# A change to a kernel

A Trainium2 kernel in Tile. Each change is traced through the code before it is run; then its result is given, and at the end why.

## The inputs

From the reference program:

~~~python
D_MODEL = 1024
BATCH = 1
SEQ = 256
DEPTH = 2
D_MIX = D_MODEL
SSD_INNER = D_MIX // 2
SSD_HEAD_DIM = 64
SSD_HEADS = SSD_INNER // SSD_HEAD_DIM
SSD_GROUPS = 2
SSD_STATE = 128
SSD_CONV = 4
SSD_CHUNK = 128
SSD_XBC = SSD_INNER + 2 * SSD_GROUPS * SSD_STATE
POOL_WIDTH = D_MIX // 4
POOL_GROUPS = 4
POOL_GROUP_DIM = POOL_WIDTH // POOL_GROUPS
ATTN_WIDTH = D_MIX - SSD_INNER - POOL_WIDTH
ATTN_HEAD_DIM = 64
ATTN_HEADS = ATTN_WIDTH // ATTN_HEAD_DIM
ROPE_DIM = ATTN_HEAD_DIM // 4
ROPE_THETA = 500000.0
MOBA_BLOCK = 256
MOBA_TOPK = 3
MOBA_QCHUNK = 64
D_FF = 2816
RMS_EPS = 1e-6
OFF_Z = 0
OFF_XBC = OFF_Z + SSD_INNER
OFF_DT = OFF_XBC + SSD_XBC
OFF_POOL = OFF_DT + SSD_HEADS
OFF_Q = OFF_POOL + POOL_WIDTH
OFF_K = OFF_Q + ATTN_WIDTH
OFF_V = OFF_K + ATTN_WIDTH
IN_COLS = OFF_V + ATTN_WIDTH
GRID_W = 64
CTX_LEN = 256
HEAD_DIM = 64
N_HEADS_A = 8
N_KV_A = 2
N_HEADS_B = 8
N_KV_B = 2
G_A = N_HEADS_A // N_KV_A
G_B = N_HEADS_B // N_KV_B
QA = N_HEADS_A * HEAD_DIM
def setup_inputs(seed=0):
    out = dict(first_inputs(seed))
    for name, value in second_inputs(seed + 1).items():
        if name != "x":
            out[name + "_2"] = value
    return out
def setup_inputs(seed=0):
    import zlib
    import numpy as np
    out = dict(_drawn_inputs(seed))
    spreads = {}
    factors = {'conv_b': 4.274,
     'ctx_2': 6.201,
     'ada_b_2': 4.182,
     'norm1_g_2': 3.318,
     'norm2_g_2': 3.616,
     'qnorm_a_2': 8.0,
     'knorm_a_2': 8.0,
     'qnorm_b_2': 8.0,
     'knorm_b_2': 8.0,
     'sink_b_2': 8.0}
    for name, (base, spread) in spreads.items():
        noise = np.random.default_rng([zlib.crc32(name.encode()), seed]).standard_normal(out[name].shape)
        drawn = base * np.exp(spread * noise) if base else spread * noise
        out[name] = jnp.asarray(drawn.astype(out[name].dtype))
    for name, factor in factors.items():
        out[name] = (out[name] * factor).astype(out[name].dtype)
    return out
~~~

## The kernel

This version passes the check below. Parts that the changes do not touch are left out, as marked.

~~~python
from contextlib import ExitStack
import numpy as np
import concourse.bass as bass
import concourse.tile as tile
from concourse import mybir
from concourse._compat import with_exitstack
F32 = mybir.dt.float32
F32R = mybir.dt.float32r
BF16 = mybir.dt.bfloat16
I32 = mybir.dt.int32
AF = mybir.ActivationFunctionType
OP = mybir.AluOpType
AX = mybir.AxisListType
PSUM = bass.MemoryType.PSUM
T = 256
D = 1024
DFF = 2816
DFE = 3584
NE = 8
EPS = 1e-6
NEG = -1e30
RAW_BUFS = 5
WT_BUFS = 7
HOT = 30
CAP = 3
STEPS = 99
ACC_BUFS = 5
MOE_AHEAD = 5
TAIL = 7
def _cols(*ranges):
    return np.concatenate([np.arange(a, b) for a, b in ranges])
def _chunked(name, idx, n_k, widths):
    out, c0 = [], 0
    for w in widths:
        nk = 2048 // w
        out.append([(name, idx, k0, nk, c0, w, None) for k0 in range(0, n_k, nk)])
        c0 += w
    return out
def _ff(gate, up, down, idx, dff):
    n = dff // 512
    widths = [512] * n + ([dff - 512 * n] if dff % 512 else [])
    out = []
    for a, b in zip(_chunked(gate, idx, 8, widths), _chunked(up, idx, 8, widths)):
        out += a + b
    out += _chunked(down, idx, dff // 128, [1024])[0]
    return out
_MIX_COLS = [_cols((1800, 2312)), _cols((1544, 1800), (2312, 2568)), _cols((512, 1024)), _cols((1024, 1536)),
             _cols((0, 512))]
_ATT_COLS = [_cols((512, 640), (1280, 1408), (640, 768), (1408, 1536)), _cols((0, 512)), _cols((768, 1280))]
_CONV_COLS = [_cols((1024, 1536)), _cols((2048, 2560)), _cols((0, 512))] + list(_cols(*[r for i in range(4, 8) for r in (
    (1024 + 128 * i, 1152 + 128 * i), (2048 + 128 * i, 2176 + 128 * i), (128 * i, 128 * i + 128))]).reshape(3, 512))
_OUT_K = [4, 6, 0, 2]
_ADA = [(0, 1, 0), (0, 0, 0), (0, 1, 1), (0, 0, 1), (0, 2, 0), (0, 4, 0), (0, 3, 0), (0, 5, 0),
        (1, 1, 0), (1, 0, 0), (1, 2, 0), (1, 4, 0), (1, 3, 0), (1, 5, 0)]
def _by_cols(name, idx, col_lists):
    return [(name, idx, k0, 4, 0, 512, c) for c in col_lists for k0 in (0, 4)]
# ... lines 57 to 66 left out
    for ff, tiles in block1:
        n = share.pop(0) if ff else 0
        at = [4 + i * (20 if share else 17) // n for i in range(n)]
# ... lines 70 to 83 left out
def _fill(dst, inputs, t):
    name, idx, k0, nk, c0, w, cols = t
    m = inputs[name][idx]
    if name == "attn_w_out_2":
        m = m.reshape(2, 2, 4, 64, D).transpose(0, 2, 1, 3, 4).reshape(D, D)
    m = m[k0 * 128:(k0 + nk) * 128]
    m = m[:, c0:c0 + w] if cols is None else m[:, cols]
    dst.reshape(128, nk, w)[...] = m.reshape(nk, 128, w).transpose(1, 0, 2)
def _pp(v):
    return np.moveaxis(v.reshape(-1, 128), 0, 1)
# ... lines 94 to 111 left out
def _pack_rows(i):
    return {
        "ff1_post0": i["ff1_norm_post"][0], "ff1_post1": i["ff1_norm_post"][1],
        "mix_post0": i["mix_norm_post"][0], "mix_post1": i["mix_norm_post"][1],
        "ff2_post0": i["ff2_norm_post"][0], "ff2_post1": i["ff2_norm_post"][1],
        "n1_0": i["norm1_g_2"][0], "n1_1": i["norm1_g_2"][1],
        "n2_0": i["norm2_g_2"][0], "n2_1": i["norm2_g_2"][1],
        **{f"ada_b{l}{v}": i["ada_b_2"][l][1024 * v:1024 * v + 1024] for l in range(2) for v in range(6)},
    }
def _pack_small(i):
    return {
        "dt_bias0": i["dt_bias"][0], "dt_bias1": i["dt_bias"][1],
        "a_log0": i["a_log"][0], "a_log1": i["a_log"][1],
        "d_skip0": i["d_skip"][0], "d_skip1": i["d_skip"][1],
        "qa": i["qnorm_a_2"][0], "qb": i["qnorm_b_2"][0],
        "ka": i["knorm_a_2"][0], "kb": i["knorm_b_2"][0],
        "sink": i["sink_b_2"][0],
    }
# ... lines 130 to 162 left out
    def whole(parts):
        return {k: np.ascontiguousarray(v, dtype=f) for k, v in parts.items()}
    return whole(out), whole(moe), band.reshape(128, 1088), tri
def _offsets(parts):
    out, o = {}, 0
    for k, v in parts.items():
        w = v.shape[-1]
        out[k] = (o, o + w)
        o += w
    return out
class _Weights:
    def __init__(self, nc, raw_pool, wt_pool, dram, kinds, on_ada=None, start=0):
        self.nc, self.raw_pool, self.wt_pool, self.dram, self.kinds = nc, raw_pool, wt_pool, dram, kinds
        self.on_ada = on_ada
        self.raw, self.parts = {}, []
        self.n_dma = self.n_split = start
        self.half = 0
        self.live = 0
    def load(self, upto):
        while self.n_dma < min(upto, len(self.kinds)):
            t = self.raw_pool.tile([128, 2048], F32, name="raw")
            self.nc.sync.dma_start(t, self.dram[self.n_dma])
            self.raw[self.n_dma] = t
            self.n_dma += 1
    def pump(self, n=1, cap=CAP):
        nc = self.nc
        while n and self.n_split < len(self.kinds):
# ... lines 190 to 196 left out
            else:
                src = raw[:, 1024 * self.half:1024 * self.half + 1024]
                hi = self.wt_pool.tile([128, 1024], F32R, name="whi")
                lo = self.wt_pool.tile([128, 1024], F32R, name="wlo")
# ... lines 201 to 211 left out
    def take(self, w):
        if not self.parts:
            self.pump(cap=WT_BUFS)
        hi, lo = self.parts.pop(0)
        k = 1024 // w
        return hi.rearrange("p (k n) -> p k n", k=k), lo.rearrange("p (k n) -> p k n", k=k)
    def done(self, n=1):
        self.live -= n
@with_exitstack
def decoder_kernel(ctx: ExitStack, tc: tile.TileContext, x, start, ctx_in, weights, pp, rows, small, cc, cm, band, tri, out,
                   kinds, offs, stop=None):
    nc = tc.nc
    V, S, G, PE = nc.vector, nc.scalar, nc.gpsimd, nc.tensor
    const = ctx.enter_context(tc.tile_pool(name="const", bufs=1))
    rawp = ctx.enter_context(tc.tile_pool(name="rawp", bufs=RAW_BUFS))
    wtp = ctx.enter_context(tc.tile_pool(name="wtp", bufs=WT_BUFS))
    keep = ctx.enter_context(tc.tile_pool(name="keep", bufs=1))
    nrm = ctx.enter_context(tc.tile_pool(name="nrm", bufs=1))
    acc = ctx.enter_context(tc.tile_pool(name="acc", bufs=ACC_BUFS, space=PSUM))
    tps = ctx.enter_context(tc.tile_pool(name="tps", bufs=8 - ACC_BUFS, space=PSUM))
    drm = ctx.enter_context(tc.tile_pool(name="drm", bufs=1, space=bass.MemoryType.DRAM))
    h = [keep.tile([128, D], F32, name=f"h{t}") for t in range(2)]
    nc.sync.dma_start(h[0], x[0:128])
    st0 = const.tile([128, 136], F32, name="st0")
    nc.sync.dma_start(st0, start)
    ident = st0[:, 0:128]
    cct = const.tile([128, cc.shape[1]], F32, name="cct")
    ppt = const.tile([128, pp.shape[1]], F32, name="ppt")
    smt = const.tile([128, small.shape[1]], F32, name="smt")
    def P(name):
        a, b = offs["pp"][name]
        return ppt[:, a:b]
    def C(name):
        a, b = offs["cc"][name]
        return cct[:, a:b]
    def SM(name):
        a, b = offs["small"][name]
        return smt[:, a:b]
    half = const.tile([128, 8], F32, name="half")
    V.memset(half, -0.5)
    owners, n_banks = [None] * ACC_BUFS, 0
    def bank(name="acc"):
        nonlocal n_banks
        own = owners[n_banks % ACC_BUFS]
        if own is not None:
            owners[n_banks % ACC_BUFS] = None
            drain(*own)
        t = acc.tile([128, 512], F32, name=name, tag="acc")
        number[id(t)] = n_banks, t
        n_banks += 1
        return t
    number = {}
    def reads(g, tiles, stage=None):
        for t in tiles:
            owners[number.pop(id(t))[0] % ACC_BUFS] = g, stage
        return g
    def tbank(name="tp"):
        return tps.tile([128, 512], F32, name=name, tag="tp")
    def r32(a):
        return a.bitcast(F32)
    def mm3(o, ah, al, bh, bl, start, stop):
        PE.matmul(o, ah, bh, start=start, stop=False)
        PE.matmul(o, ah, bl, start=False, stop=False)
        PE.matmul(o, al, bh, start=False, stop=stop)
    bg = []
    stages = {}
    def advance(g):
        try:
            with tc.high_priority(HOT) if g in fin and HOT else ExitStack():
                next(g)
            stages[g] += 1
            return True
        except StopIteration:
            bg.remove(g)
            del stages[g]
            return False
    def tick(n=1, pump=1):
        for _ in range(n):
            for _ in range(STEPS):
                if bg:
                    advance(bg[0])
            W.pump(pump)
    def add(g):
        bg.append(g)
        stages[g] = 0
        return g
    def drain(g=None, stage=None):
        if g is not None and g not in stages:
            return
        while bg:
            first = bg[0]
            while not (first is g and stage is not None and stages[g] >= stage):
                if not advance(first):
                    break
            if first is g:
                break
    scratch = drm.tile([14, D], F32, name="scratch")
    ada = {"n": 0, "k": 0, "acc": None, "pool": None}
    sil = const.tile([128, 16], F32, name="sil")
    def ada_finish(n, a):
        l, v, _ = _ADA[n]
        pool = ada["pool"]
        b = pool.tile([64, 512], F32, name="adab", tag="adab")
# ... lines 315 to 317 left out
        if v in (1, 4):
            g = pool.tile([64, 512], F32, name="adag", tag="adag")
# ... lines 320 to 337 left out
    def on_ada(raw):
        k = ada["k"]
        if k == 0:
            if ada["open"] is not None:
                drain(ada["open"])
            ada["acc"] = ada["pool"].tile([128, D], F32, name="adaacc", tag="adaacc")
        a = ada["acc"]
# ... lines 345 to 356 left out
    W = _Weights(nc, rawp, wtp, weights, kinds, on_ada)
    masks = const.tile([128, 4, 128], F32R, name="masks")
# ... lines 359 to 365 left out
    def square(a, ss, scale):
        w = a.shape[-1]
        junk = nrm.tile([128, 512], BF16, name="junk", tag="junk")
        S.activation(junk[:, :w], a, AF.Square, scale=scale, accum_out=ss)
    def root(ss, eps, n=1):
        r = nrm.tile([128, 2], F32, name="rs", tag="rs", bufs=4)
        if n == 2:
            V.tensor_scalar(r[:, 0:1], ss[:, 0:1], ss[:, 1:2], eps, OP.add, OP.add)
        else:
            V.tensor_scalar(r[:, 0:1], ss[:, 0:1], eps, None, OP.add)
        G.tensor_tensor(r[:, 1:2], r[:, 0:1], half[:, 0:1], OP.pow)
        return r[:, 1:2]
    def sums():
        return nrm.tile([128, 2], F32, name="ss", tag="ss", bufs=4)
    def turned(xn, xh, xl, t, gain, bias=None):
        for q in range(2):
# ... lines 382 to 393 left out
            else:
                m = nrm.tile([128, 4, 128], F32, name="mod", tag="nt", bufs=2)
# ... lines 396 to 401 left out
    def pre_norm(t, xT, gain, bias=None, src=None, ss=None):
        if src is not None:
            xn = nrm.tile([128, D], F32, name="xn", tag="xn")
# ... lines 405 to 413 left out
        if src is None:
            xn = nrm.tile([128, D], F32, name="xn", tag="xn")
# ... lines 416 to 418 left out
    def residual(t, ps, row, factor=None):
# ... lines 420 to 428 left out
        for j in range(2):
            sl = slice(512 * j, 512 * j + 512)
            m = nrm.tile([128, 512], F32, name="nt", tag="nt", bufs=2)
# ... lines 432 to 441 left out
    def new_xT():
        return tuple(keep.tile([128, 2, 8, 128], F32R, name=n, tag=n) for n in ("xh", "xl"))
    def then(row, factor, gain=None, bias=None, nxt=None):
        new = []
        def next_xT():
            nonlocal xT
            if not new:
                new.append(new_xT())
                xT = new[0]
            return xT
        def finish(t, ps):
            ss = yield from residual(t, ps, row, factor)
            if gain is not None:
                yield from pre_norm(t, next_xT, gain, bias, ss=ss)
            if nxt is not None:
                yield from nxt(t, ss)
        return finish
    def load_row(src, name="row"):
        r = keep.tile([128, D], F32, name=name, tag="row")
        nc.sync.dma_start(r, src.partition_broadcast(128))
        return r
    def row_of(name):
        return rows[offs["rows"][name]]
    def mul_tok(o, x_, k0, w, t, first, last):
        xh, xl = x_
        wh, wl = w
        nk = wh.shape[1]
        for k in range(nk):
            mm3(o, xh[:, t, k0 + k], xl[:, t, k0 + k], wh[:, k], wl[:, k], first and k == 0, last and k == nk - 1)
    def chunk_tok(x_, w, after=None):
        nk = 1024 // w
        ps = [bank() for _ in range(2)]
        for i in range(8 // nk):
            wt = W.take(w)
            for t in range(2):
                mul_tok(ps[t][:, :w], x_, i * nk, wt, t, i == 0, (i + 1) * nk == 8)
                if t == 1:
                    W.done()
                tick()
        return ps
    def pair_head(widths, free_a=True, after_a=None):
        drain(fin[0])
        x_ = xT
        wa, wb = widths
# ... lines 486 to 490 left out
        for t in range(2):
            if t == 1:
                drain(fin[1])
            pa[t] = bank()
            for i in range(na):
# ... lines 496 to 518 left out
    def out_tok(y_, ktiles, n_tail, finish, ready=None):
# ... lines 520 to 522 left out
        def part(i, wt, t):
            for j in range(2):
                js = slice(512 * j, 512 * j + 512)
                mm3(ps[t][j], yh[:, t, ktiles[i]], yl[:, t, ktiles[i]], wt[0][:, 0, js], wt[1][:, 0, js],
                    i == 0, i == n - 1)
        for i in range(n - n_tail):
            if ready and i in ready:
                drain(ready[i])
            wt = W.take(1024)
            for t in range(2):
# ... lines 533 to 535 left out
                tick()
        drain()
        tail = []
        for t in range(2):
# ... lines 540 to 547 left out
    def phase(name, side=None):
        return tc.tile_pool(name=name, bufs=1, side=side, reuse_waits="tile")
    def ff(dff, finish, mid=None):
        nkt = dff // 128
        with phase("hid", "right") as hp, ExitStack() as es:
            hh = hp.tile([128, 2, nkt, 128], F32R, name="hh")
            hl = hp.tile([128, 2, nkt, 128], F32R, name="hl")
            if mid is None:
                ada["pool"] = es.enter_context(phase("adp"))
            with phase("ffp") as fp:
                if mid is not None:
                    ada["pool"] = fp
                hidden_tok(nkt, hh, hl, dff, fp)
                drain()
            if mid is not None:
                mid()
            out_tok((hh, hl), list(range(nkt)), TAIL, finish)
    def hidden_tok(nkt, hh, hl, dff, fp):
        def gates(g, w, a):
            for t in range(2):
                s = fp.tile([128, 512], F32, name="act", tag="act", bufs=4)
                S.activation(s[:, :w], g[t][:, :w], AF.Tanh, scale=0.5)
                a.append(s)
            yield
            for t in range(2):
                V.scalar_tensor_tensor(a[t][:, :w], a[t][:, :w], 1.0, g[t][:, :w], OP.add, OP.mult)
        def hidden(u, w, a):
            for t in range(2):
                V.scalar_tensor_tensor(a[t][:, :w], a[t][:, :w], 0.5, u[t][:, :w], OP.mult, OP.mult)
            yield
        def turn(a, w, k0):
            yield
            n = w // 128
            for t in range(2):
                tp = tbank()
                for j in range(n):
                    PE.transpose(tp[:, 128 * j:128 * j + 128], a[t][:, 128 * j:128 * j + 128], ident)
                tv = tp[:, :w].rearrange("p (k n) -> p k n", k=n)
                o = hh[:, t, k0:k0 + n]
                S.activation(o, tv, AF.Copy)
                V.tensor_sub(hl[:, t, k0:k0 + n], tv, r32(o))
                yield
# ... lines 590 to 603 left out
    def dump(tiles):
        drain()
        for t, a in enumerate(tiles):
            nc.sync.dma_start(out[t * 128:(t + 1) * 128], a)
    def mixer(l, finish):
        nonlocal xT
        with phase("mix") as mp:
            bnd = mp.tile([128, 4, 272], F32, name="bnd")
            nc.sync.dma_start(bnd, band.rearrange("p (g n) -> p g n", g=4))
            yh = mp.tile([128, 2, 8, 128], F32R, name="yh")
            yl = mp.tile([128, 2, 8, 128], F32R, name="yl")
# ... lines 615 to 617 left out
            for t in range(2):
                a = mp.tile([128, 8, 64], F32, name="qk", tag=f"qk{t}")
                S.activation(a, pq[t].rearrange("p (h d) -> p h d", h=8), AF.Copy)
                qk.append(a)
            for t in range(2):
                a = mp.tile([128, 512], F32, name="uv", tag=f"uv{t}")
                S.activation(a, pu[t], AF.Copy)
                uv.append(a)
            def rope():
                for t in range(2):
                    a = qk[t]
                    u = mp.tile([128, 2, 8, 16], F32, name="ro", tag="ro")
                    for i, tab in enumerate(("rope1c", "rope1s")):
                        V.tensor_tensor(u[:, i], a[:, :, 0:16],
                                        C(tab)[:, None, 16 * t:16 * t + 16].to_broadcast([128, 8, 16]), OP.mult)
                    V.tensor_add(a[:, :, 0:8], u[:, 0, :, 0:8], u[:, 1, :, 8:16])
                    V.tensor_add(a[:, :, 8:16], u[:, 0, :, 8:16], u[:, 1, :, 0:8])
                    yield
            def small_weights():
                V.tensor_scalar(cw[:, 0:32], P(f"conv_w{l}"), 0.5, None, OP.mult)
                V.tensor_scalar(cw[:, 32:40], P(f"conv_b{l}"), 0.5, None, OP.mult)
                wd = P(f"w_dt{l}").rearrange("p (k n) -> p k n", k=8)
                V.tensor_copy(wdh, wd)
                V.tensor_sub(wdl, wd, r32(wdh))
                S.activation(an, SM(f"a_log{l}"), AF.Exp)
                V.tensor_scalar(an, an, -1.0, None, OP.mult)
                yield
            cw = mp.tile([128, 40], F32, name="cw")
            wdh = mp.tile([128, 8, 8], F32R, name="wdh")
            wdl = mp.tile([128, 8, 8], F32R, name="wdl")
            an = mp.tile([128, 8], F32, name="an")
            add(small_weights())
            g_rope = add(rope())
            def conv(xp, cv, c):
# ... lines 652 to 659 left out
                th = nrm.tile([128, 4, T], F32, name="th", tag="xn")
# ... lines 661 to 664 left out
            def project_conv(c):
                wts = []
                xp = mp.tile([128, 4, T + 3], F32, name="xp", tag="xp", bufs=2)
                G.memset(xp[:, :, 0:3], 0.0)
                cv = mp.tile([128, 4, T], F32, name="cv", tag=f"cv{c}")
# ... lines 670 to 684 left out
            cx, g_cx = project_conv(0)
            drain(g_rope)
            qkT = mp.tile([128, 4, T], F32, name="qkT", tag="qkT")
            for t in range(2):
# ... lines 689 to 694 left out
            dt = mp.tile([128, 16], F32, name="dt")
            sp = mp.tile([128, 5, 16], F32, name="sp")
            am = mp.tile([128, 16], F32, name="am")
            dT = mp.tile([8, T], F32, name="dT")
# ... lines 699 to 703 left out
            def scores(t):
                nk = 128 * (t + 1)
                banks = [bank() for _ in range(2)]
                views = [ps.rearrange("p (j n) -> p j n", j=2)[:, :, 0:nk] for ps in banks]
                late = masks[:, 2 - t:3].rearrange("p a n -> p (a n)")
                for v in views:
                    PE.matmul(v, identr, late[:, None, :].to_broadcast([128, 2, nk]), start=True, stop=False)
                for hd in range(4):
                    b = 64 * (hd % 2)
                    PE.matmul(views[hd % 2][:, hd // 2], qkT[b:b + 64, hd // 2, 128 * t:128 * t + 128],
                              qkT[b:b + 64, 2 + hd // 2, 0:nk], start=False, stop=hd >= 2, tile_position=(b, 0))
                return views, banks
            def softmax(t, banks):
                nk = 128 * (t + 1)
                if t == 0:
                    p = mp.tile([128, 4, nk], F32, name="p", tag="qk0")
                else:
                    p = nrm.tile([128, 4, nk], F32, name="p", tag="xn")
                pa.append(p)
                mx = mp.tile([128, 4], F32, name="mx", tag="mx", bufs=2)
                sm = mp.tile([128, 4], F32, name="sm", tag="sm", bufs=2)
                for hp in range(2):
                    V.tensor_reduce(mx[:, hp:hp + 3:2], banks[hp], axis=AX.X, op=OP.max)
                V.tensor_scalar(mx, mx, -0.125, None, OP.mult)
                yield
                for hd in range(4):
                    S.activation(p[:, hd], banks[hd % 2][:, hd // 2], AF.Exp, scale=0.125, bias=mx[:, hd:hd + 1],
                                 accum_out=sm[:, hd:hd + 1])
                yield
# ... lines 733 to 755 left out
            sc = [scores(t) for t in range(2)]
            drain(g_cx)
            pa = []
            for t in range(2):
                reads(add(softmax(t, sc[t][0])), sc[t][1], 2)
            def pool():
# ... lines 762 to 771 left out
                mT = nrm.tile([128, 512], F32, name="mT", tag="nt", bufs=2)
# ... lines 773 to 789 left out
            acs = mp.tile([128, 32], F32, name="acs")
            nac = mp.tile([128, 16], F32, name="nac")
            dec = mp.tile([128, 8], F32, name="dec")
            eac = mp.tile([128, 8], F32, name="eac")
            seg = []
            def decays():
# ... lines 796 to 806 left out
                for t in range(2):
                    sg = mp.tile([128, 8, 128], F32, name="seg", tag="xp", bufs=2)
# ... lines 809 to 821 left out
            xdt = [mp.tile([128, 8, 64], F32, name="xdt", tag=f"xdt{t}") for t in range(2)]
            dx = [mp.tile([128, 8, 64], F32, name="dx", tag=f"dx{t}") for t in range(2)]
            bt = mp.tile([128, 2, 128], F32, name="bt")
            dsk = SM(f"d_skip{l}")
            def by_tokens(t):
                tp = tbank()
                for j in range(4):
                    PE.transpose(tp[:, 128 * j:128 * j + 128], cx[:, j, 128 * t:128 * t + 128], ident)
                tv = tp.rearrange("p (h d) -> p h d", h=8)
                V.tensor_tensor(xdt[t], tv, dt[:, 8 * t:8 * t + 8, None].to_broadcast([128, 8, 64]), OP.mult)
                V.tensor_tensor(dx[t], tv, dsk[:, :, None].to_broadcast([128, 8, 64]), OP.mult)
            def within(t):
                ps = tbank()
                for g in range(2):
                    PE.matmul(ps[:, 128 * g:128 * g + 128], cbc[:, g, 128 * t:128 * t + 128],
                              cbc[:, 2 + g, 128 * t:128 * t + 128], start=True, stop=True)
                for g in range(2):
                    V.tensor_tensor(seg[t][:, 4 * g:4 * g + 4], seg[t][:, 4 * g:4 * g + 4],
                                    ps[:, None, 128 * g:128 * g + 128].to_broadcast([128, 4, 128]), OP.mult)
# ... lines 841 to 843 left out
            def turn_p():
                for kt in range(2):
                    a = mp.tile([128, 4, 128 * (2 - kt)], F32, name="pT", tag=("qkT", "qk1")[kt])
                    for t in range(kt, 2):
                        tp = tbank()
                        for hd in range(4):
                            PE.transpose(tp[:, 128 * hd:128 * hd + 128], pa[t][:, hd, 128 * kt:128 * kt + 128], ident)
                        S.activation(a[:, :, 128 * (t - kt):128 * (t - kt) + 128],
                                     tp.rearrange("p (h n) -> p h n", h=4), AF.Copy)
                        yield
                    pT.append(a)
# ... lines 855 to 877 left out
            for t in range(2):
                a = mp.tile([128, 512], F32, name="sz", tag=f"sz{t}")
# ... lines 880 to 882 left out
            def ssd():
# ... lines 884 to 892 left out
                xdd = nrm.tile([128, 8, 64], F32, name="xdd", tag="nt", bufs=2)
# ... lines 894 to 902 left out
                stt = nrm.tile([128, 512], F32, name="stt", tag="nt", bufs=2)
# ... lines 904 to 909 left out
                yo = nrm.tile([128, 8, 64], F32, name="yo", tag="nt", bufs=2)
# ... lines 911 to 916 left out
            def y_diag(t):
                ps = tbank()
                for hd in range(8):
                    PE.matmul(ps[:, 64 * hd:64 * hd + 64], seg[t][:, hd], xdt[t][:, hd], start=True, stop=True)
                V.tensor_add(dx[t], dx[t], ps.rearrange("p (h d) -> p h d", h=8))
            def gate(t):
# ... lines 923 to 940 left out
                yield
            drain(g_dec)
            drain(g_cbc)
            add(turn_p())
            g_val = add(values())
            add(ssd())
            row = load_row(row_of(f"mix_post{l}"))
            drain(g_pool)
            out_tok((yh, yl), [4, 5, 6, 7, 0, 1, 2, 3], 7, finish(row), ready={2: g_val})
    colv = const.tile([128, 8, 8], F32, name="colv")
    def load_cols():
        for j, n in enumerate((0, 1, 2, 3, 5, 6, 8, 9)):
            nc.sync.dma_start(colv[:, j], scratch[n].rearrange("(k p) -> p k", p=128))
    early = ExitStack()
    ctxT = []
    def context():
        cp = early.enter_context(phase("ctxp"))
        ctxT.extend((cp, [cp.tile([128, 2, 8, 128], F32R, name=n, tag=n) for n in ("wide_h", "wide_l")]))
        for t in range(2):
            add(pre_norm(t, lambda: ctxT[1], colv[:, 2], colv[:, 3], src=ctx_in[128 * t:128 * t + 128]))
        drain()
    def attention(finish):
        with phase("att") as ap:
            tab = keep.tile([128, 8, 2, 64], F32, name="tab", tag="row")
            kk = [[ap.tile([128, 512], F32R, name=f"kk{m}{i}") for i in range(2)] for m in range(2)]
            qq = [[ap.tile([128, 4, T], F32R, name=f"qq{m}{i}") for i in range(2)] for m in range(2)]
            vt = ap.tile([128, 4, 256], F32, name="vt")
            def tables():
                for i, (g, r) in enumerate([(g, r) for g in ("qa", "ka", "qb", "kb") for r in ("rope2c", "rope2s")]):
                    V.tensor_tensor(tab[:, i], C(r).rearrange("p (t d) -> p t d", t=2),
                                    SM(g)[:, None, :].to_broadcast([128, 2, 64]), OP.mult)
                    if i % 4 == 3:
                        yield
            def squares(ps, nh, scale, eps):
                w = 64 * nh
                sq = nrm.tile([128, 512], F32, name="hsq", tag="nt", bufs=2)
                S.activation(sq[:, :w], ps, AF.Square, scale=scale)
                ms = ap.tile([128, 2, 8], F32, name="hms", tag="hms", bufs=6)
                V.tensor_reduce(ms[:, 0, :nh], sq[:, :w].rearrange("p (h d) -> p h d", h=nh), axis=AX.X, op=OP.add)
                V.tensor_scalar(ms[:, 0, :nh], ms[:, 0, :nh], eps, None, OP.add)
                G.tensor_tensor(ms[:, 1, :nh], ms[:, 0, :nh], half[:, :nh], OP.pow)
                return ms[:, 1, :nh]
            def keys(ps, kt, t):
                S.activation(vt[:, kt], ps[:, 256:512], AF.Copy)
                r = squares(ps[:, 0:256], 4, 0.125, EPS)
                yield
                a = ap.tile([128, 4, 64], F32, name="ka", tag="ka")
                V.tensor_tensor(a, ps[:, 0:256].rearrange("p (h d) -> p h d", h=4),
                                r[:, :, None].to_broadcast([128, 4, 64]), OP.mult)
                a4 = a.rearrange("p (m h) d -> p m h d", m=2)
                if t is None:
                    for m in range(2):
                        V.tensor_tensor(a4[:, m], a4[:, m], SM(("ka", "kb")[m])[:, None, :].to_broadcast([128, 2, 64]),
                                        OP.mult)
                else:
                    tabs = tab.rearrange("p (m x) t d -> p m x t d", m=2)
                    ct, st = (tabs[:, :, i, t][:, :, None, :].to_broadcast([128, 2, 2, 64]) for i in (2, 3))
                    u = nrm.tile([128, 2, 2, 64], F32, name="ru", tag="nt", bufs=2)
                    V.tensor_tensor(u, a4, st, OP.mult)
                    V.tensor_tensor(a4, a4, ct, OP.mult)
                    for i in range(2):
                        V.tensor_add(a4[:, :, :, i::2], a4[:, :, :, i::2], u[:, :, :, 1 - i::2])
                yield
                tp = tbank()
                for m in range(2):
                    PE.transpose(tp[:, 128 * m:128 * m + 128], a[:, 2 * m:2 * m + 2].rearrange("p h d -> p (h d)"), ident)
                for m in range(2):
                    S.activation(kk[m][0][:, 128 * kt:128 * kt + 128], tp[:, 128 * m:128 * m + 128], AF.Copy)
                for m in range(2):
                    V.tensor_sub(kk[m][1][:, 128 * kt:128 * kt + 128], tp[:, 128 * m:128 * m + 128],
                                 r32(kk[m][0][:, 128 * kt:128 * kt + 128]))
            def queries(ps, m, t):
                a = ap.tile([128, 8, 64], F32, name="qa", tag="qa")
                u = nrm.tile([128, 8, 64], F32, name="ru", tag="nt", bufs=2)
                pv = ps.rearrange("p (h d) -> p h d", h=8)
                V.tensor_tensor(u, pv, tab[:, 4 * m + 1, t][:, None, :].to_broadcast([128, 8, 64]), OP.mult)
                V.tensor_tensor(a, pv, tab[:, 4 * m, t][:, None, :].to_broadcast([128, 8, 64]), OP.mult)
                d = ap.tile([128, 4, 2, 64], F32, name="paired", tag="paired")
                av, uv = (x.rearrange("p (v j) d -> p v j d", v=2) for x in (a, u))
                dv = d.rearrange("p j v d -> p v j d")
                for i in range(2):
                    V.tensor_add(dv[:, :, :, i::2], av[:, :, :, i::2], uv[:, :, :, 1 - i::2])
                qr[m, t] = squares(ps, 8, 1.0, 64 * EPS)
                yield
                tp = tbank()
                for j in range(4):
                    PE.transpose(tp[:, 128 * j:128 * j + 128], d[:, j].rearrange("p v d -> p (v d)"), ident)
                tv = tp.rearrange("p (j n) -> p j n", j=4)
                o = qq[m][0][:, :, 128 * t:128 * t + 128]
                S.activation(o, tv, AF.Copy)
                V.tensor_sub(qq[m][1][:, :, 128 * t:128 * t + 128], tv, r32(o))
            qr = {}
            add(tables())
            pkv, pqa, wkv = pair_head([512, 512], False, lambda t, ps: reads(add(keys(ps, 2 + t, t)), [ps]))
            for t in range(2):
                reads(add(queries(pqa[t], 0, t)), pqa[t:t + 1])
            for t in range(2):
                pc = bank()
                for i in range(4):
                    mul_tok(pc, ctxT[1], 2 * i, wkv[i], t, i == 0, i == 3)
                    if t == 1:
                        W.done()
                    tick()
                reads(add(keys(pc, t, None)), [pc])
            pqb = chunk_tok(xT, 512)
            y_ = tuple(ctxT[0].tile([128, 2, 8, 128], F32R, name=n, tag=n) for n in ("wide_h", "wide_l"))
            for t in range(2):
                reads(add(queries(pqb[t], 1, t)), pqb[t:t + 1])
            def scores(m, j, t):
                banks, live = [bank(), bank()], []
                for n, (a, b) in enumerate(((0, 0), (0, 1), (1, 0))):
                    for v in range(2):
                        vs = slice(64 * v, 64 * v + 64)
                        PE.matmul(banks[v], qq[m][a][vs, j, 128 * t:128 * t + 128], kk[m][b][vs], start=n == 0,
                                  stop=n == 2 and m == 0, tile_position=(64 * v, 0))
                for v, ps in enumerate(banks):
                    if m == 1:
                        o, msk = (ps[:, 384:512], m_hi) if t == 0 else (ps[:, 256:384], m_lo)
                        PE.matmul(o, identr, msk, start=False, stop=True)
                    mx = ap.tile([128, 4], F32, name="amx", tag="amx", bufs=6)
                    V.tensor_reduce(mx[:, 0:1], ps, axis=AX.X, op=OP.max)
                    hd = 4 * v + j
                    r = qr[m, t][:, hd:hd + 1]
                    if m == 1:
                        sk = SM("sink")[:, hd:hd + 1]
                        V.scalar_tensor_tensor(mx[:, 0:1], mx[:, 0:1], r, sk, OP.mult, OP.max)
                        V.tensor_scalar(mx[:, 1:2], mx[:, 0:1], -1.0, None, OP.mult)
                    else:
                        V.tensor_scalar(mx[:, 1:2], mx[:, 0:1], r, -1.0, OP.mult, OP.mult)
                    p = ap.tile([128, 512], F32, name="ap", tag="ap", bufs=4)
                    S.activation(p, ps, AF.Exp, scale=r, bias=mx[:, 1:2], accum_out=mx[:, 2:3])
                    if m == 1:
                        S.activation(mx[:, 3:4], sk, AF.Exp, bias=mx[:, 1:2])
                        V.tensor_add(mx[:, 2:3], mx[:, 2:3], mx[:, 3:4])
                    V.reciprocal(mx[:, 2:3], mx[:, 2:3])
                    live.append((p, mx))
                return live
            def turn(live, t, pts):
                for v, (p, mx) in enumerate(live):
                    G.tensor_scalar(p, p, mx[:, 2:3], 1.0, OP.mult, OP.mult)
                    tp = tbank()
                    for kt in range(4):
                        PE.transpose(tp[:, 128 * kt:128 * kt + 128], p[:, 128 * kt:128 * kt + 128], ident)
                    S.activation(pts[v][:, :, 128 * t:128 * t + 128], tp.rearrange("p (k n) -> p k n", k=4), AF.Copy)
            def values(m, j, pts):
                po = bank()
                for kt in range(4):
                    for n in range(2):
                        c = 128 * m + 64 * n
                        PE.matmul(po[64 * n:64 * n + 64, 0:T], vt[:, kt, c:c + 64], pts[n][:, kt],
                                  start=kt == 0, stop=kt == 3, tile_position=(0, 64 * n))
                pv = po[:, 0:T].rearrange("p (t n) -> p t n", t=2)
                S.activation(y_[0][:, :, 4 * m + j], pv, AF.Copy)
                V.tensor_sub(y_[1][:, :, 4 * m + j], pv, r32(y_[0][:, :, 4 * m + j]))
            units = [(m, j, t) for m in range(2) for j in range(4) for t in range(2)]
            live = scores(*units[0])
            for i, (m, j, t) in enumerate(units):
                ahead = scores(*units[i + 1]) if i + 1 < len(units) else None
                if t == 0:
                    pts = [ap.tile([128, 4, T], F32, name="pt", tag="pt", bufs=2) for _ in range(2)]
                turn(live, t, pts)
                if t == 1:
                    values(m, j, pts)
                live = ahead
                tick()
            row = load_row(scratch[4])
            out_tok(y_, list(range(8)), 7, finish(row))
    def conv_mixer(finish):
        with phase("cvp") as cp:
            yh = cp.tile([128, 2, 8, 128], F32R, name="cyh")
            yl = cp.tile([128, 2, 8, 128], F32R, name="cyl")
            taps = P("conv_w_2")
            row = load_row(scratch[10])
            z4 = cp.tile([128, 4, T + 2], F32, name="z4")
            for i in (0, T + 1):
                G.memset(z4[:, :, i:i + 1], 0.0)
            pc, pu, _ = pair_head([512, 512])
            xh, xl = xT
            def product(t):
                c = cp.tile([128, 512], F32, name="c4", tag="c4", bufs=2)
                S.activation(c, pc[t], AF.Copy)
                V.tensor_mul(c, c, pu[t])
                yield
                tp = tbank()
                for j in range(4):
                    PE.transpose(tp[:, 128 * j:128 * j + 128], c[:, 128 * j:128 * j + 128], ident)
                S.activation(z4[:, :, 128 * t + 1:128 * t + 129], tp.rearrange("p (j n) -> p j n", j=4), AF.Copy)
            for t in range(2):
                reads(add(product(t)), [pc[t], pu[t]])
            def conv(ch, z, pcu, pb):
                if z is None:
                    c = cp.tile([128, T], F32, name="cc", tag="cc", bufs=2)
                    S.activation(c, pcu[:, 0:T], AF.Copy)
                    z = cp.tile([128, T + 2], F32, name="cz", tag="cz", bufs=2)
                    G.memset(z[:, 0:1], 0.0)
                    G.memset(z[:, T + 1:T + 2], 0.0)
                    V.tensor_mul(z[:, 1:T + 1], c, pcu[:, T:2 * T])
                yield
                a = cp.tile([128, T], F32, name="ca", tag="ca", bufs=2)
                V.tensor_scalar(a, z[:, 0:T], taps[:, ch:ch + 1], None, OP.mult)
                for i in (1, 2):
                    V.scalar_tensor_tensor(a, z[:, i:i + T], taps[:, 8 * i + ch:8 * i + ch + 1], a, OP.mult, OP.add)
                V.tensor_mul(a, a, pb)
                av = a.rearrange("p (t n) -> p t n", t=2)
                S.activation(yh[:, :, ch], av, AF.Copy)
                yield
                V.tensor_sub(yl[:, :, ch], av, r32(yh[:, :, ch]))
            wts, col = [], 4
            def block(o):
                nonlocal wts, col
                if col == 4:
                    wts, col = [], 0
                for k in range(8):
                    if col == 0 and k % 2 == 0:
                        wts.append(W.take(512))
                    wh, wl = wts[k // 2]
                    mm3(o, wh[:, k % 2, 128 * col:128 * col + 128], wl[:, k % 2, 128 * col:128 * col + 128],
                        xh[:, :, k], xl[:, :, k], k == 0, k == 7)
                    if col == 3 and k % 2:
# ... lines 1160 to 1177 left out
    def moe(moep):
        mt = moep.tile([128, cm.shape[1]], F32, name="cmt")
        nc.sync.dma_start(mt, cm)
        def M(name):
            a, b = offs["cm"][name]
            return mt[:, a:b]
        hh = [moep.tile([128, D], F32R, name=f"mh{t}") for t in range(2)]
        hl = [moep.tile([128, D], F32R, name=f"ml{t}") for t in range(2)]
        gate = moep.tile([128, 2, 8], F32, name="gate")
        mask = moep.tile([128, 2, 8], F32, name="mask")
        rank = moep.tile([128, 2, 8], F32, name="rank")
        rt = P("router").rearrange("p (k n) -> p k n", k=8)
        rh = moep.tile([128, 8, 8], F32R, name="rh")
        rl = moep.tile([128, 8, 8], F32R, name="rl")
# ... lines 1192 to 1194 left out
        def prep(t, ss, pool):
            nonlocal xT
            if t == 0:
                xT = new_xT()
                for i in range(2):
                    mrow.append(pool.tile([128, D], F32, name="mrow", tag=f"mrow{i}"))
# ... lines 1201 to 1204 left out
            a = nrm.tile([128, D], F32, name="h2", tag="xn")
# ... lines 1206 to 1222 left out
            lg = moep.tile([128, 8], F32, name="lg", tag="lg", bufs=2)
            V.tensor_copy(lg, ps[:, 0:8])
            gt = moep.tile([128, 8, 8], F32, name="gt", tag="gt")
            eq = moep.tile([128, 8, 8], F32, name="eq", tag="eq")
# ... lines 1227 to 1231 left out
            place = moep.tile([128, 8], F32, name="place", tag="place")
            V.tensor_reduce(place, gt, axis=AX.X, op=OP.add)
            V.tensor_scalar(mask[:, t], place, 1.5, None, OP.is_lt)
            m1 = moep.tile([128, 2], F32, name="m1", tag="m1", bufs=2)
# ... lines 1236 to 1244 left out
        def experts(pool, stream, base, row, head=None):
# ... lines 1246 to 1248 left out
            if base:
                rk = pool.tile([128, 2, 8], F32, name="rk")
# ... lines 1251 to 1253 left out
            def step():
                if bg:
                    advance(bg[0])
                stream.pump(1, MOE_AHEAD)
            def gather(e):
                p = [pool.tile([128, 128], F32R, name="oneh", tag=f"oneh{t}", bufs=2) for t in range(2)]
# ... lines 1260 to 1278 left out
                oneh[e] = pool.tile([128, T], F32R, name="onehT", tag="onehT", bufs=2)
                S.activation(oneh[e], tp[:, 0:256], AF.Copy)
                picks[e] = p
            def gates(g, a):
                s = pool.tile([128, 512], F32, name="mact", tag="mact", bufs=3)
                a.append(s)
                S.activation(s, g, AF.Tanh, scale=0.5)
                yield
                V.scalar_tensor_tensor(s, s, 1.0, g, OP.add, OP.mult)
            def hidden(u, a, fh, fl, k0):
                s = a[0]
                V.scalar_tensor_tensor(s, s, 0.5, u, OP.mult, OP.mult)
                yield
                tp = tbank()
                for j in range(4):
                    PE.transpose(tp[:, 128 * j:128 * j + 128], s[:, 128 * j:128 * j + 128], ident)
                tv = tp.rearrange("p (k n) -> p k n", k=4)
                S.activation(fh[:, k0:k0 + 4], tv, AF.Copy)
                V.tensor_sub(fl[:, k0:k0 + 4], tv, r32(fh[:, k0:k0 + 4]))
            def put_back(e, po):
                ys = []
                for j in range(2):
                    m = nrm.tile([128, 512], F32, name="ym", tag="nt", bufs=2)
                    V.tensor_mul(m, po[j], row[:, 512 * j:512 * j + 512])
                    a = pool.tile([128, 512], F32R, name="yeh", tag="yeh", bufs=2)
                    b = pool.tile([128, 512], F32R, name="yel", tag="yel", bufs=2)
# ... lines 1305 to 1308 left out
                yield
                pt = oneh.pop(e)
                for t in range(2):
                    for j in range(2):
                        ps = tbank()
                        for n in range(2):
                            PE.matmul(ps, pt[:, 128 * t:128 * t + 128], ys[j][n], start=n == 0, stop=n == 1)
                        o = h[t][:, 512 * j:512 * j + 512]
                        V.scalar_tensor_tensor(o, ps, gate[:, t, e:e + 1], o, OP.mult, OP.add)
                        yield
            def first_hidden(fh, fl):
                a = []
                for g, u in zip(*head):
                    s = pool.tile([128, 512], F32, name="mact", tag="mact", bufs=3)
# ... lines 1323 to 1334 left out
            add(gather(0))
            drain()
            for e in range(NE):
                c = e % 2
                fh = pool.tile([128, nkt, 128], F32R, name="fh", tag="fh")
                fl = pool.tile([128, nkt, 128], F32R, name="fl", tag="fl")
# ... lines 1341 to 1357 left out
                for i in range(nkt):
                    if i == 8:
                        drain(last)
                        if e + 1 < NE:
                            add(gather(e + 1))
# ... lines 1363 to 1367 left out
                    step()
                drain()
                reads(add(put_back(e, po)), po, 2)
            drain()
        def run():
            drain()
            ps = tbank()
            for t in range(2):
# ... lines 1376 to 1381 left out
            most = moep.tile([1, 2], F32, name="most")
            V.tensor_reduce(most[:, 0:1], ps[0:1, 16:24], axis=AX.X, op=OP.max)
            mosti = moep.tile([1, 1], I32, name="mosti")
# ... lines 1385 to 1401 left out
    tr = nrm.tile([128, 256], F32, name="tr", tag="nt", bufs=2)
# ... lines 1403 to 1406 left out
    st = nrm.tile([128, 16], F32, name="silt")
# ... lines 1408 to 1411 left out
    for l in range(2):
        row = load_row(row_of(f"ff1_post{l}"))
# ... lines 1414 to 1417 left out
        if stop == f"mix_{l}":
            return dump(h)
        drain(fin[1])
        row = load_row(row_of(f"ff2_post{l}"))
        if l == 0:
# ... lines 1423 to 1432 left out
    row = load_row(scratch[7])
# ... lines 1434 to 1464 left out
def _build(nc, arrays, kinds, offs, **kw):
    args = {k: nc.dram_tensor(f"in_{k}_dram", a.shape, F32, kind="ExternalInput").ap() for k, a in arrays.items()}
    out = nc.dram_tensor("out_0_dram", (T, D), F32, kind="ExternalOutput").ap()
    with tile.TileContext(nc) as tc:
        decoder_kernel(tc, *args.values(), out, kinds, offs, **kw)
def kernel(**inputs):
    import concourse.bacc as _bacc
    from concourse.bass_utils import run_bass_kernel_spmd as _run
    nc = _bacc.Bacc("TRN2", target_bir_lowering=False, num_devices=1)
    arrays, kinds, offs = _arrays(inputs)
    _build(nc, arrays, kinds, offs)
    r = _run(nc, [{f"in_{k}_dram": a for k, a in arrays.items()}], core_ids=[0])
    return r.results[0]["out_0_dram"].reshape(1, T, D)
~~~

## The check

Each version is built for the chip and then run in the instruction-level simulator with its race detector on. The run must end, and the outputs must be finite and agree with the reference within bounds. A version can fail by a data race, a semaphore race, a deadlock, NaN or inf, wrong values, a read of memory that it has not written, or a refusal by the build. The simulator fills memory that was never written with NaN and refuses most reads of bytes that still belong to an earlier tile. Tile gives a tile its slot at its first write; tiles of one tag take their slots in the order in which the code first writes them, while other ready work may be reordered; a deadlock over slots is found when the kernel is built. The race detector takes semaphore waits and drains, with what follows from them, as order. Queue order serves between TensorE's matmuls and transposes, except in the row-tile case below; on another engine it does not order a compute instruction's write after an earlier compute instruction's read, whatever the distance. It also counts as data races, when nothing orders them, two engines on one PSUM bank and 32-partition quadrant, reads included; two matmuls from different row tiles of one tiling mode into one bank and quadrant; and two Pool instructions in which different Q7 cores both read or both write the same 16 partitions, the cores being counted from each operand's start partition. A wait on an engine's compute instruction covers its earlier compute instructions. Most reads of SBUF or PSUM bytes last written under another tensor's name are refused, padding included.

## Change 1, to the kernel above

~~~diff
--- before.py
+++ after.py
@@ -1010,12 +1010,13 @@
                     V.tensor_sub(kk[m][1][:, 128 * kt:128 * kt + 128], tp[:, 128 * m:128 * m + 128],
                                  r32(kk[m][0][:, 128 * kt:128 * kt + 128]))
             def queries(ps, m, t):
-                a = ap.tile([128, 8, 64], F32, name="qa", tag="qa")
+                ad = ap.tile([128, 2, 8, 64], F32, name="qa", tag="pt", bufs=2)
+                a, d = ad[:, 0], ad[:, 1]
                 u = nrm.tile([128, 8, 64], F32, name="ru", tag="nt", bufs=2)
                 pv = ps.rearrange("p (h d) -> p h d", h=8)
                 V.tensor_tensor(u, pv, tab[:, 4 * m + 1, t][:, None, :].to_broadcast([128, 8, 64]), OP.mult)
                 V.tensor_tensor(a, pv, tab[:, 4 * m, t][:, None, :].to_broadcast([128, 8, 64]), OP.mult)
-                d = ap.tile([128, 4, 2, 64], F32, name="paired", tag="paired")
+                d = d.rearrange("p (j v) d -> p j v d", v=2)
                 av, uv = (x.rearrange("p (v j) d -> p v j d", v=2) for x in (a, u))
                 dv = d.rearrange("p j v d -> p v j d")
                 for i in range(2):
@@ -1057,7 +1058,7 @@
                     if m == 1:
                         o, msk = (ps[:, 384:512], m_hi) if t == 0 else (ps[:, 256:384], m_lo)
                         PE.matmul(o, identr, msk, start=False, stop=True)
-                    mx = ap.tile([128, 4], F32, name="amx", tag="amx", bufs=6)
+                    mx = ap.tile([128, 4], F32, name="amx", tag="amx", bufs=8)
                     V.tensor_reduce(mx[:, 0:1], ps, axis=AX.X, op=OP.max)
                     hd = 4 * v + j
                     r = qr[m, t][:, hd:hd + 1]
@@ -1067,7 +1068,7 @@
                         V.tensor_scalar(mx[:, 1:2], mx[:, 0:1], -1.0, None, OP.mult)
                     else:
                         V.tensor_scalar(mx[:, 1:2], mx[:, 0:1], r, -1.0, OP.mult, OP.mult)
-                    p = ap.tile([128, 512], F32, name="ap", tag="ap", bufs=4)
+                    p = ap.tile([128, 512], F32, name="ap", tag="ap", bufs=6)
                     S.activation(p, ps, AF.Exp, scale=r, bias=mx[:, 1:2], accum_out=mx[:, 2:3])
                     if m == 1:
                         S.activation(mx[:, 3:4], sk, AF.Exp, bias=mx[:, 1:2])
@@ -1093,6 +1094,7 @@
                 S.activation(y_[0][:, :, 4 * m + j], pv, AF.Copy)
                 V.tensor_sub(y_[1][:, :, 4 * m + j], pv, r32(y_[0][:, :, 4 * m + j]))
             units = [(m, j, t) for m in range(2) for j in range(4) for t in range(2)]
+            drain()
             live = scores(*units[0])
             for i, (m, j, t) in enumerate(units):
                 ahead = scores(*units[i + 1]) if i + 1 < len(units) else None
~~~

### Trace

1. Hunks in order.
 - Hunk 1: `queries` drops tags "qa" and "paired" (one slot each, 2048 bytes per partition) and takes one tile `ad` [128, 2, 8, 64] F32 under tag "pt", `bufs=2`. `a` and `d` become its two halves.
 - Hunk 2: `d` is re-viewed by `d.rearrange("p (j v) d -> p j v d", v=2)`.
 - Hunk 3: tag "amx" goes from 6 to 8 slots.
 - Hunk 4: tag "ap" goes from 4 to 6 slots of 2048 bytes.
 - Hunk 5: `drain()` is added before `live = scores(*units[0])`.

2. Shapes. `ad[:, 0]` and `ad[:, 1]` are each [128, 8, 64]. The view of `d` splits 8 into j=4, v=2, giving [128, 4, 2, 64], exactly the old "paired" shape. `dv` is then [128, 2, 4, 64], matching `av` and `uv`, which come from "p (v j) d". For i=0 the add writes even columns from `uv[..., 1::2]`; for i=1 it writes odd columns from `uv[..., 0::2]`. `d[:, j]` merges v and d into 128 contiguous elements for the transpose. All values land as before.

3. Overlap inside `ad`. Could a write to `d` destroy `a`? The halves are bytes 0–2047 and 2048–4095, so they are disjoint. VectorE writes `a` and reads it in the adds; the Trainium skill's VectorE page warns that the DRAIN does not make a same-engine read-after-write safe, but both views belong to one tracked tile, for which Tile generates the waits. The second `u` operand is still its own "nt" tile, and all operands start at partition 0, so no quadrant mismatch enters.

4. Slots of "pt". `ad` is 2·8·64·4 = 4096 bytes and `pts` is 4·256·4 = 4096 bytes, so sharing leaves no padding difference. The first writes run:
 - q(0,0) in slot 0 and q(0,1) in slot 1.
 - q(1,0) after the transposes of q(0,0), and q(1,1) after those of q(0,1).
 - Unit 0's `pts[0]` after the transposes of q(1,0), and `pts[1]` after those of q(1,1).
 - The pair for j=1 after `values` of j=0; a middle pair and the last pair (m=1, j=3) wait likewise on the preceding `values`.

5. Could that chain close into a cycle? `advance(bg[0])` always runs the first generator, so one `queries` body reaches its transposes before the next starts. Each wait therefore points to work traced earlier. The transposes need only `d`, `ident` and a `tbank`, whose slots are freed by the copies and subtracts. Nothing in a `queries` body needs `pts`.

6. Without hunk 5, could a `pts` write precede a pending q(1,t)? The added `drain()` closes it: with `g` None the inner loop advances each generator until `advance` returns False, and `bg` ends empty. So all `qr[m, t]`, `qq` and `kk` writes are traced before `scores`. Later `bank()` calls meeting an old owner hit `g not in stages` and return. The drain takes no weight and adds no wait on a later tile.

7. Reads of stale bytes in a reused slot. `a` is written whole by one multiply; `d` is covered by the even and odd columns. `pts[v]` columns 0–127 come at t=0 and 128–255 at t=1, and `values` reads all 256 only when `t == 1`. Nothing reads another tile's residue.

8. "ap" and "amx". Each unit makes two of each, and at most `live` plus `ahead` are held, that is four. Six and eight slots only postpone reuse. `G.tensor_scalar(p, p, ...)` is unchanged, in place on the same partitions per Q7 core, with its scalar in `mx`.

9. Space. Removed: 2048 + 2048. Added: 2·2048 for "ap", plus two small "amx" slots, 64 bytes when padded to 32. In the attention pool:
 - kk 8192, qq 16384, vt 4096, ka 1024, hms 384;
 - pt 8192, amx 256, ap 12288.

 That makes 50816, against 50752 before. The other pools contribute 40960 raw, 57344 split weights, 28672 keep, 16384 context, plus constants and norms whose widths are partly in left-out lines (`_pack_pp`, `_shape_consts`). The Trainium skill gives about 208 KiB usable; the full sum cannot be formed exactly, but growth is 64 bytes.

10. Weighing. No fault is met. The riskiest new access is the first `pts` write into slots just used by q(1,0) and q(1,1); the added `drain()` puts their transposes earlier in the trace, and slot release waits for them. A small remainder lies in 64 bytes on an unseen total. The forecast is that the version passes.

Verdict before the run: it passes the check (chance of passing: 92 in 100).

### Result

The version passed the check.

## Why change 1 passed

A near version deadlocked:

~~~text
DeadlockException: Deadlock detected!
Tile row_9791 (needed by I-9792, InstDMACopy from kernel.py::461) is waiting for a slot of tag 'row' (without tag= or offset=, a tile's tag is its name) of pool 'keep' (bufs=1); all of that tag's slots are held by tab_8597.
Tile whi_9865 (needed by I-9867, InstActivation from kernel.py::201) is waiting for a slot of tag 'whi' (without tag= or offset=, a tile's tag is its name) of pool 'wtp' (bufs=7); all of that tag's slots are held by whi_9001, whi_9017, whi_9035, whi_9809, whi_9833, whi_9843, whi_9855.
[cut]
~~~

From that version to this one:

~~~diff
--- before.py
+++ after.py
@@ -1095,4 +1095,5 @@
                 V.tensor_sub(y_[1][:, :, 4 * m + j], pv, r32(y_[0][:, :, 4 * m + j]))
             units = [(m, j, t) for m in range(2) for j in range(4) for t in range(2)]
+            drain()
             live = scores(*units[0])
             for i, (m, j, t) in enumerate(units):
~~~

The fragile place is the order of first writes in tag "pt" (`bufs=2`), now shared by `ad` and `pts`. The added `drain()` before `live = scores(*units[0])` traces both `queries(pqb[t], 1, t)` to their transposes first, so `pts` follow them and a waiting `ad` never stands behind `pts`.

Without that line, no tick runs between the adding of these generators and the first `pts` write. Number the banks of `pqb` n and n+1. The scores of units 0 and 1 take n+2 to n+5; with ACC_BUFS = 5, n+5 reuses the first, so only q(1,0) is drained. Unit 0's `turn` then writes both `pts`, and `tick()` traces q(1,1), whose `ad` needs a "pt" slot held until `values(0, 0, pts)`. Before that call, unit 1's `turn` must write its `tbank` tiles, which in the order of tag "tp" stand behind the one that q(1,1)'s transposes write, and those transposes read `ad`. That is a cycle through "pt" and "tp".

The message fits: `tab`, read by q(1,1), stays held, so `row` waits, and the `whi` slots fill behind `out_tok`. The "pt" entry is likely in the cut part. The rule, first writes of one tag in code order, comes from the check's description.

On a chip. No chip run of this version is shown, and a pass in the simulator leaves that open.

The trace in hindsight. Step 6 decided it, with step 4's slot order: `drain()` empties `bg` before the first `pts` write. Only a count in step 1 is false, and nothing rests on it: the diff prints four hunks, and its first holds what the trace lists as hunks 1 and 2. Recounted: 50816 against 50752 bytes, and 40960, 57344, 28672 and 16384 for the other pools all hold. Step 6 asked what happens without the drain but did not follow the pending q(1,1) to its `tbank`, so the near version's cycle through "tp" and "pt" stayed unnamed; steps 4 and 5 give the passing order only. Step 9 left the total open because widths lie in left-out lines; the pass settles that space sufficed.

To carry over. When a tile of a pending generator moves to a tag shared with a later loop, check that every generator's first write is traced before the loop's, and whether releasing the loop's tiles needs a tile of another tag whose first write stands behind that generator's.
